# A change to a kernel

A Trainium2 kernel in Tile for eight cores. Each change is traced through the code before it is run; then its result is given, and at the end why.

## The inputs

From the reference program:

~~~python
D_MODEL = 1024
BATCH = 1
SEQ = 512
DEPTH = 2
MLA_HEADS = 8
MLA_Q_LORA = 256
MLA_KV_LORA = 128
MLA_NOPE = 64
MLA_ROPE = 32
MLA_V = 64
MLA_WIDTH = MLA_HEADS * MLA_V
DIFF_HEADS = 4
DIFF_HEAD_DIM = 64
DIFF_WIDTH = DIFF_HEADS * 2 * DIFF_HEAD_DIM
DIFF_ROT = DIFF_HEAD_DIM // 4
ROPE_THETA = 500000.0
Q_BLOCK = 128
DEEPNORM_ALPHA = (2 * DEPTH) ** 0.25
DEEPNORM_BETA = (8 * DEPTH) ** -0.25
LN_EPS = 1e-5
RMS_EPS = 1e-6
IN_SPLITS = (MLA_Q_LORA, MLA_KV_LORA, MLA_ROPE, MLA_WIDTH,
             DIFF_WIDTH, DIFF_WIDTH, DIFF_WIDTH, DIFF_WIDTH, 2 * D_MODEL)
IN_COLS = sum(IN_SPLITS)
kernel_name = "hybrid_mla_diffattn_gated_deepnorm"
_drawn_inputs = setup_float32
def setup_float32(seed: int = 0) -> dict:
    key = jax.random.key(0)
    ks = jax.random.split(key, 16)
    f32 = jnp.float32
    def nrm(k, shape, scale):
        return jax.random.normal(k, shape, f32) * scale
    return {
        "x": jax.random.normal(ks[0], (BATCH, SEQ, D_MODEL), f32),
        "w_in": nrm(ks[1], (DEPTH, D_MODEL, IN_COLS), D_MODEL ** -0.5),
        "g_q": 1.0 + nrm(ks[2], (DEPTH, MLA_Q_LORA), 0.02),
        "w_q_up": nrm(ks[3], (DEPTH, MLA_Q_LORA, MLA_HEADS * (MLA_NOPE + MLA_ROPE)), MLA_Q_LORA ** -0.5),
        "g_kv": 1.0 + nrm(ks[4], (DEPTH, MLA_KV_LORA), 0.02),
        "w_kv_up": nrm(ks[5], (DEPTH, MLA_KV_LORA, MLA_HEADS * (MLA_NOPE + MLA_V)), MLA_KV_LORA ** -0.5),
        "diff_lambda": nrm(ks[6], (DEPTH, 4, DIFF_HEAD_DIM), 0.1),
        "g_diff": 1.0 + nrm(ks[7], (DEPTH, 2 * DIFF_HEAD_DIM), 0.02),
        "w_branch_a": nrm(ks[8], (DEPTH, MLA_WIDTH, D_MODEL), MLA_WIDTH ** -0.5),
        "w_branch_b": nrm(ks[9], (DEPTH, DIFF_WIDTH, D_MODEL), DIFF_WIDTH ** -0.5),
        "b_merge": nrm(ks[10], (DEPTH, 2 * D_MODEL), 0.02),
        "w_out": nrm(ks[11], (DEPTH, D_MODEL, D_MODEL), D_MODEL ** -0.5 * DEEPNORM_BETA),
        "ln_gamma": 1.0 + nrm(ks[12], (DEPTH, D_MODEL), 0.02),
        "ln_beta": nrm(ks[13], (DEPTH, D_MODEL), 0.02),
    }
def setup_float32(seed=0):
    import zlib
    import numpy as np
    out = dict(_drawn_inputs(seed))
    spreads = {}
    factors = {'g_q': 8.0,
     'w_q_up': 3.677,
     'g_kv': 8.0,
     'w_kv_up': 3.32,
     'diff_lambda': 3.052,
     'g_diff': 8.0,
     'w_branch_a': 3.306,
     'b_merge': 8.0}
    for name, (base, spread) in spreads.items():
        noise = np.random.default_rng([zlib.crc32(name.encode()), seed]).standard_normal(out[name].shape)
        drawn = base * np.exp(spread * noise) if base else spread * noise
        out[name] = __import__('jax').numpy.asarray(drawn.astype(out[name].dtype))
    for name, factor in factors.items():
        out[name] = (out[name] * factor).astype(out[name].dtype)
    return out
def setup_inputs():
    return {k: jnp.asarray(v).astype(jnp.bfloat16) for k, v in setup_float32(0).items()}
~~~

## The kernel

This version passes the check below. Parts that the changes do not touch are left out, as marked.

~~~python
import math
import numpy as np
from concourse import mybir
import concourse.bass as bass
BF = mybir.dt.bfloat16
HF = mybir.dt.float16
F32 = mybir.dt.float32
AF = mybir.ActivationFunctionType
ALU = mybir.AluOpType
AX = mybir.AxisListType
# ... lines 11 to 17 stand in the diff
        "w_q_up": (None, None, c8),
        "w_kv_up": (None, None, c8),
    }
# ... lines 21 to 23 left out
def _tables():
    ang = _angles(16)
    cos, sin = np.cos(ang), np.sin(ang)
    tm = np.concatenate([cos.T, cos.T, sin.T, sin.T], axis=0) / math.sqrt(96.0)
# ... lines 28 to 30 left out
    cs = np.stack([np.concatenate([cos, cos]), np.concatenate([sin, sin])], axis=1)
    perm = np.zeros((128, 128), np.float32)
# ... lines 33 to 36 left out
    pair = np.zeros((128, 128), np.float32)
# ... lines 38 to 43 left out
    hmat = np.stack([eye, perm, eye * np.float32(ah), eye * (a4 - np.float32(ah))], axis=1).astype(np.float16)
    return tm.astype(np.float32), kr, cs.astype(np.float16), hmat, pair
def kernel(tc, ins, outs):
# ... lines 47 to 51 left out
    hm_d = nc.inline_tensor(hm_np, name="hm_d")
    pair_d = nc.inline_tensor(pair_np, name="pair_d")
    import ml_dtypes
    idb_d = nc.inline_tensor(np.eye(128).astype(ml_dtypes.bfloat16), name="idb_d")
    pid = nc.sync.partition_id()
    pid_v = nc.vector.partition_id()
# ... lines 58 to 63 stand in the diff
            tc.sbuf_pool(name="wts", bufs=1) as wp, \
# ... lines 65 to 73 stand in the diff
            return ps_a.tile([128, 512], F32, name="pA", tag="a")
        def pT(dt=HF):
            return ps_t.tile([128, 1024], dt, name="pT", tag="t")
        ld = nc.sync.dma_start
        chain = []
        def cld(out, in_):
            i = ld(out=out, in_=in_)
            if len(chain) >= DEPTH:
                tc.add_manual_dep(i.ins, chain[-DEPTH].ins.name, mybir.DependencyInfo(mybir.DependencyClass.Sync, mybir.DependencyReason.DATA), reason="paced load")
            chain.append(i)
            return i
        xall = cp.tile([128, 4, 1024], BF, name="xall", tag="big8")
# ... lines 86 to 92 stand in the diff
            for j in range(2):
                cld(out=wc[:, 4 * j:4 * j + 4, 0:416], in_=w_in[l, j * 512:(j + 1) * 512, 0:416].rearrange("(k p) c -> p k c", p=128))
        def load_mla(l):
            w = wp.tile([128, 2, 96], BF, name=f"wqraw{l}")
            ld(out=w[:], in_=ins["w_q_up"][l, :, :].rearrange("(k p) c -> p k c", p=128))
            wkv = wp.tile([128, 128], BF, name=f"wkv{l}")
            ld(out=wkv[:], in_=ins["w_kv_up"][l, :, :])
            return w, wkv
        def prep_mla(l, w):
            wq = wp.tile([128, 2, 128], BF, name=f"wq{l}")
            nc.gpsimd.tensor_copy(out=wq[:, :, 0:96], in_=w[:])
            nc.gpsimd.tensor_scalar_mul(out=wq[:, :, 96:112], in0=w[:, :, 80:96], scalar1=-1.0)
            nc.gpsimd.tensor_copy(out=wq[:, :, 112:128], in_=w[:, :, 64:80])
            return wq
        bases = (928, 1440, 1952, 2464)
        def load_d(l, j):
            w = wp.tile([128, 8, 128], BF, name=f"wd{j}", tag=f"wd{j}")
            cld(out=w[:], in_=w_in[l, :, bass.ds(hd * 128 + bases[j], 128)].rearrange("(k p) c -> p k c", p=128))
            return w
        def load_ga(l):
            wga = wp.tile([128, 8, 64], BF, name="wga", tag="wga")
# ... lines 114 to 199 stand in the diff
                for h in range(2):
                    nc.tensor.matmul(C[h * 64:(h + 1) * 64, 0:256], lhsT=lhs(k), rhs=wc[:, KO[k], h * 256:(h + 1) * 256], start=i == 0, stop=i == n - 1)
                i += 1
        def c_post(C, l, junk):
            ms = sp.tile([128, 1], F32, name="ms")
# ... lines 205 to 212 stand in the diff
            nc.vector.tensor_mul(out=rb[64:128, 0:16], in0=C[64:128, 144:160], in1=krt[64:128, 32:48])
            nc.vector.tensor_mul(out=rb[64:128, 16:32], in0=C[64:128, 128:144], in1=krt[64:128, 48:64])
            cl = sp.tile([128, 256], F32, name="cl")
# ... lines 216 to 222 left out
        def c_send(chl):
# ... lines 224 to 230 left out
            cg = sp.tile([128, 2, 2, 2, 512], HF, name="cg")
            with tc.collective(replica_groups=G8, shared_outs=[cg[:]], sems=1, stream="c") as cc:
                inc = cc.remote_dma_broadcast_einops(cg[:].rearrange("p s j g (r f) -> p (s j g) r f", r=8), csend[:], remote_sem=cc.sems[0], repeat="R p k f -> S p k R f")
                cc.wait_inc(cc.sems[0], inc, acquire=[cg[:]])
            return cg
        def a2a(dst, src, stream):
# ... lines 237 to 246 stand in the diff
        x1 = None
        for l in range(2):
            last = l == 1
            nv = 1 if last else 2
            junk = sp.tile([128, 512], F32, name="junk")
# ... lines 252 to 262 stand in the diff
            KD = pS()
# ... lines 264 to 281 stand in the diff
            nc.tensor.matmul(RQ[:, 0:256], lhsT=perm, rhs=qk[:, 0:256], start=True, stop=True)
            qkc = sp.tile([128, 768], HF, name="qkc")
            qks = sp.tile([128, 768], HF, name="qks")
            qkr = sp.tile([128, 768], HF, name="qkr")
            for sl in (slice(256, 768), slice(0, 256)):
                R = RK if sl.start else RQ
                ts = slice(0, 512) if sl.start else bass.ds(par_v * 256, 256)
# ... lines 289 to 297 stand in the diff
                nc.tensor.matmul(S[:], lhsT=qkr[ml, u * 128:(u + 1) * 128], rhs=qkr[ml, 256:768], start=True, stop=True)
                return S
# ... lines 300 to 308 stand in the diff
                nc.vector.reduce_max(nm[:], S[:], axis=AX.X, negate=True)
                P = pp.tile([128, 512], HF, name="P", tag="P")
                nc.scalar.activation(out=P[:], in_=S[:], func=AF.Exp, bias=nm[:], accum_out=rs)
                return P
            def trans(P, on_act):
                tps = pT()
                for k in range(4):
                    nc.tensor.transpose(tps[:, k * 128:(k + 1) * 128], P[:, k * 128:(k + 1) * 128], idh)
                PT = pp.tile([128, 4, 128], HF, name="PT", tag="PT")
                iv = tps[:, 0:512].rearrange("p (k f) -> p k f", k=4)
                if on_act:
                    nc.scalar.copy(out=PT[:], in_=iv)
# ... lines 321 to 385 stand in the diff
                for j in range(2):
                    nc.tensor.matmul(Q[:], lhsT=wq[:, j, :], rhs=cg[:, s, j, 0, :], start=i == 0, stop=i == 3)
                    i += 1
# ... lines 389 to 418 stand in the diff
                lexp = cp.tile([128, 4], F32, name="lexp")
                nc.scalar.activation(out=lexp[:], in_=lsum[:], func=AF.Exp)
# ... lines 421 to 505 stand in the diff
                nc.tensor.matmul(OUT[:], lhsT=hmat[:, 3, :], rhs=xo[:], start=False, stop=False)
            else:
# ... lines 508 to 527 stand in the diff
                load_c(1)
# ... lines 529 to 561 stand in the diff
                og = cp.tile([128, 8, 512], BF, name="og", tag="big8")
                with tc.collective(replica_groups=G8, shared_outs=[og[:]], sems=1, stream="o") as cc:
                    inc = cc.remote_dma_broadcast_einops(og[:], xf[:], remote_sem=cc.sems[0], repeat="R p f -> S p R f")
# ... lines 565 to 568 left out
            else:
                x1h = cp.tile([128, 512], HF, name="x1h")
                x1 = sp.tile([128, 512], F32, name="x1")
# ... lines 572 to 577 stand in the diff
                    for j in range(2):
                        nc.tensor.transpose(tx[:, j * 128:(j + 1) * 128], x1h[:, b * 256 + j * 128:b * 256 + (j + 1) * 128], idh)
                    ksl = slice(4 * b, 4 * b + 4)
                    nc.scalar.copy(out=xTown[0][:, ksl, :], in_=tx[:, 0:256].rearrange("p (k f) -> p k f", k=4))
                    with tc.collective(replica_groups=G8, shared_outs=[xT[:, ksl, :]], sems=1, stream=f"x{b}") as cc:
                        inc = cc.remote_dma_broadcast_einops(xT[:, ksl, :].rearrange("p k (r f) -> p k r f", r=8), xTown[0][:, ksl, :], remote_sem=cc.sems[0], repeat="R p k f -> S p k R f")
# ... lines 584 to 593 stand in the diff
~~~

## The check

Each version is built for the chip and then run in the instruction-level simulator with its race detector on. The run must end, and the outputs must be finite and agree with the reference within bounds. A version can fail by a data race, a semaphore race, a deadlock, NaN or inf, wrong values, a read of memory that it has not written, or a refusal by the build. The simulator fills memory that was never written with NaN and refuses most reads of bytes that still belong to an earlier tile. Tile gives a tile its slot at its first write; tiles of one tag take their slots in the order in which the code first writes them, while other ready work may be reordered; a deadlock over slots is found when the kernel is built.

## Change 1, to the kernel above

~~~diff
--- before.py
+++ after.py
@@ -11,7 +11,7 @@
 ROPE_THETA = 500000.0
 ALPHA = 4 ** 0.25
 G8 = [list(range(8))]
-DEPTH = 3
+DEPTH = 2
 def input_shard_spec():
     c8 = ("core_a", "core_b", "hbm")
     return {
@@ -58,6 +58,7 @@
     pid_t = nc.tensor.partition_id()
     par_v = pid_v % 2
     par_t = pid_t % 2
+    par_s = nc.scalar.partition_id() % 2
     hd = pid // 2
     w_in = ins["w_in"]
     with tc.sbuf_pool(name="const", bufs=1) as cp, \
@@ -65,9 +66,9 @@
             tc.sbuf_pool(name="wts2", bufs=2) as wp2, \
             tc.sbuf_pool(name="work", bufs=1) as sp, \
             tc.sbuf_pool(name="soft", bufs=3) as pp, \
-            tc.tile_pool(name="ps_s", bufs=3, space=bass.MemoryType.PSUM) as ps_s, \
+            tc.tile_pool(name="ps_s", bufs=4, space=bass.MemoryType.PSUM) as ps_s, \
             tc.tile_pool(name="ps_t", bufs=2, space=bass.MemoryType.PSUM) as ps_t, \
-            tc.tile_pool(name="ps_a", bufs=3, space=bass.MemoryType.PSUM) as ps_a:
+            tc.tile_pool(name="ps_a", bufs=2, space=bass.MemoryType.PSUM) as ps_a:
         def pS():
             return ps_s.tile([128, 512], F32, name="pS", tag="s")
         def pA():
@@ -86,7 +87,7 @@
         idb = cp.tile([128, 128], BF, name="idb")
         nc.scalar.dma_start(out=idb[:], in_=idb_d[:, :])
         for t in range(4):
-            (ld if t % 2 == 0 else nc.scalar.dma_start)(out=xall[:, t, :], in_=ins["x"][0, t * 128:(t + 1) * 128, :])
+            ld(out=xall[:, t, :], in_=ins["x"][0, t * 128:(t + 1) * 128, :])
         wc = wp.tile([128, 8, 512], BF, name="wc")
         nc.gpsimd.memset(wc[:, :, 416:512], 0.0)
         def load_c(l):
@@ -114,86 +115,92 @@
             cld(out=wga[:], in_=w_in[l, :, bass.ds(pid * 64 + 416, 64)].rearrange("(k p) c -> p k c", p=128))
             return wga
         def load_gates(l):
-            wg = wp.tile([128, 8, 2, 128], BF, name="wg", tag="wg")
+            wg = wp.tile([128, 8, 256], BF, name="wg", tag="wg")
             for j in range(2):
-                cld(out=wg[:, :, j, :], in_=w_in[l, :, bass.ds(pid * 128 + 2976 + j * 1024, 128)].rearrange("(k p) c -> p k c", p=128))
+                cld(out=wg[:, 4 * j:4 * j + 4, :], in_=w_in[l, j * 512:(j + 1) * 512, bass.ds(pid * 256 + 2976, 256)].rearrange("(k p) c -> p k c", p=128))
             return wg
         def load_branches(l):
             wbb = wp.tile([128, 4, 1024], BF, name="wbb", tag="wbb")
             for j in range(2):
                 cld(out=wbb[:, 2 * j:2 * j + 2, :], in_=ins["w_branch_b"][l, j * 256:(j + 1) * 256, :].rearrange("(h v) c -> v h c", v=128))
             wba = wp.tile([128, 8, 1024], BF, name="wba", tag="wba")
-            for h in range(2):
-                for j in range(2):
-                    cld(out=wba[h * 64:(h + 1) * 64, 4 * j:4 * j + 4], in_=ins["w_branch_a"][l, j * 256:(j + 1) * 256, :].rearrange("(h v) c -> v h c", v=64))
+            for j in range(2):
+                cld(out=wba[0:64, 4 * j:4 * j + 4], in_=ins["w_branch_a"][l, j * 256:(j + 1) * 256, :].rearrange("(h v) c -> v h c", v=64))
             return wba, wbb
         def load_out(l):
             wo = wp2.tile([128, 8, 1024], BF, name="wo", tag="wo")
-            for j in range(4):
-                cld(out=wo[:, 2 * j:2 * j + 2, :], in_=ins["w_out"][l, j * 256:(j + 1) * 256, :].rearrange("(k p) c -> p k c", p=128))
+            for j in range(8):
+                cld(out=wo[:, j, :], in_=ins["w_out"][l, j * 128:(j + 1) * 128, :])
             return wo
         load_c(0)
-        hmat = cp.tile([128, 4, 128], HF, name="hmat")
-        ld(out=hmat[:], in_=hm_d[:, :, :])
-        idh, perm = hmat[:, 0, :], hmat[:, 1, :]
+        cs = cp.tile([128, 2, 512], HF, name="cs")
+        nc.gpsimd.memset(cs[:, 0, :], 1.0)
+        nc.gpsimd.memset(cs[:, 1, :], 0.0)
+        wd = [None] * 4
+        wd[1] = load_d(0, 1)
         krt = cp.tile([128, 64], F32, name="krt")
         ld(out=krt[64:128, :], in_=kr_d[bass.ds(pid * 64, 64), :])
         gqk = cp.tile([128, 2, 256], BF, name="gqk")
         nc.gpsimd.memset(gqk[64:128, :, 128:256], 0.0)
         ld(out=gqk[0:64, :, :].rearrange("p l c -> p (l c)"), in_=ins["g_q"][:, :].rearrange("l c -> (l c)").partition_broadcast(64))
         ld(out=gqk[64:128, :, 0:128], in_=ins["g_kv"][:, :].rearrange("l c -> (l c)").partition_broadcast(64).rearrange("p (l c) -> p l c", l=2))
-        cs = cp.tile([128, 2, 512], HF, name="cs")
-        nc.gpsimd.memset(cs[:, 0, :], 1.0)
-        nc.gpsimd.memset(cs[:, 1, :], 0.0)
-        wd = [None] * 4
-        wd[1] = load_d(0, 1)
         wd[0] = load_d(0, 0)
+        hmat = cp.tile([128, 4, 128], HF, name="hmat")
+        ld(out=hmat[:], in_=hm_d[:, :, :])
+        idh, perm = hmat[:, 0, :], hmat[:, 1, :]
         for m in (0, 64):
             ld(out=cs[m:m + 16, :, :], in_=cs_d[:, :, :])
         wd[2] = load_d(0, 2)
+        wga = load_ga(0)
         mraw = [load_mla(0)]
         tm = cp.tile([128, 512], F32, name="tm")
         nc.gpsimd.memset(tm[0:64, :], 1.0 / math.sqrt(96.0))
         ld(out=tm[64:128, :], in_=tm_d[:, :])
-        wga = load_ga(0)
         wd[3] = load_d(0, 3)
+        bmr = cp.tile([128, 2, 2], BF, name="bmr")
+        for l in range(2):
+            ld(out=bmr[:, l, :], in_=ins["b_merge"][l, bass.ds(pid * 256, 256)].rearrange("(j p) -> p j", p=128))
+        wg = load_gates(0)
         dl = cp.tile([128, 2, 4, 64], BF, name="dl")
         ld(out=dl[:], in_=ins["diff_lambda"][:, :, :].rearrange("l a d -> (l a d)").partition_broadcast(128))
         gdr = cp.tile([128, 2, 128], BF, name="gdr")
         ld(out=gdr[:], in_=ins["g_diff"][:, :].rearrange("l d -> (l d)").partition_broadcast(128))
-        bmr = cp.tile([128, 4], BF, name="bmr")
-        for l in range(2):
-            for j in range(2):
-                ld(out=bmr[:, l * 2 + j:l * 2 + j + 1], in_=ins["b_merge"][l, bass.ds(pid * 128 + j * 1024, 128)].rearrange("(p o) -> p o", o=1))
-        wg = load_gates(0)
         mraw.append(load_mla(1))
         wba, wbb = load_branches(0)
         xo = cp.tile([128, 512], BF, name="xo")
         for h in range(2):
             ld(out=xo[h * 64:(h + 1) * 64, :], in_=ins["x"][0, bass.ds(pid * 64, 64), h * 512:(h + 1) * 512])
-        wo = load_out(0)
         pair = cp.tile([128, 128], F32, name="pair")
         ld(out=pair[:], in_=pair_d[:, :])
+        wo = load_out(0)
         lng = cp.tile([128, 2, 2, 512], BF, name="lng")
-        for l in range(2):
+        def load_ln(l):
             for i, nm in enumerate(("ln_gamma", "ln_beta")):
                 for h in range(2):
                     ld(out=lng[h * 64:(h + 1) * 64, l, i, :], in_=ins[nm][l, h * 512:(h + 1) * 512].partition_broadcast(64))
+        load_ln(0)
         negh = cp.tile([128, 2], F32, name="negh")
         nc.gpsimd.memset(negh[:], -0.5)
         ybs = [cp.tile([128, 8, 64], HF, name=f"ybs{l}") for l in range(2)]
         for l in range(2):
             nc.gpsimd.memset(ybs[l][:], 0.0)
+        wz = cp.tile([128, 512], BF, name="wz")
+        nc.vector.memset(wz[:], 0.0)
+        def warm(T, n, w=512):
+            for _ in range(n):
+                nc.tensor.matmul(T[:, 0:w], lhsT=wz[:, 0:128], rhs=wz[:, 0:w], start=True, stop=True)
+        order = tc.manual_schedule(engines={mybir.EngineType.PE})
+        order.__enter__()
+        C = pA()
+        warm(C, 6)
         xT = cp.tile([128, 8, 512], BF, name="xT0", tag="xTbig")
         for t in range(4):
             tp_ = pT(BF)
             for k in range(8):
                 nc.tensor.transpose(tp_[:, k * 128:(k + 1) * 128], xall[:, t, k * 128:(k + 1) * 128], idb[:])
             iv = tp_[:].rearrange("p (k f) -> p k f", k=8)
-            if t % 2 == 0:
-                nc.vector.tensor_copy(out=xT[:, :, t * 128:(t + 1) * 128], in_=iv)
-            else:
-                nc.scalar.copy(out=xT[:, :, t * 128:(t + 1) * 128], in_=iv)
+            nc.vector.tensor_copy(out=xT[:, :, t * 128:(t + 1) * 128], in_=iv)
+            warm(C, 2 if t < 3 else 6, 256)
         def c_mm(C, lhs, wc, KO, i0, n):
             i = i0
             for k in range(8):
@@ -205,8 +212,7 @@
             nc.scalar.activation(out=junk[0:64, 0:256], in_=C[0:64, 0:256], func=AF.Square, scale=1.0 / 16.0, accum_out=ms[0:64, :])
             nc.scalar.activation(out=junk[64:128, 0:128], in_=C[64:128, 0:128], func=AF.Square, scale=1.0 / math.sqrt(128.0), accum_out=ms[64:128, :])
             rstd = sp.tile([128, 1], F32, name="rstd")
-            nc.gpsimd.tensor_scalar_add(out=rstd[:], in0=ms[:], scalar1=1e-6)
-            nc.gpsimd.tensor_tensor(out=rstd[:], in0=rstd[:], in1=negh[:, 0:1], op=ALU.pow)
+            nc.gpsimd.tensor_scalar(out=rstd[:], in0=ms[:], scalar1=1e-6, scalar2=-0.5, op0=ALU.add, op1=ALU.pow)
             ra = sp.tile([128, 32], F32, name="ra")
             rb = sp.tile([128, 32], F32, name="rb")
             nc.vector.tensor_mul(out=ra[64:128, :], in0=C[64:128, 128:160], in1=krt[64:128, 0:32])
@@ -237,10 +243,7 @@
             with tc.collective(replica_groups=G8, shared_outs=[dst[:]], sems=1, stream=stream) as cc:
                 inc = cc.remote_dma_broadcast_einops(dst[:], src[:], remote_sem=cc.sems[0], rearrange="R P S F -> S P R F")
                 cc.wait_inc(cc.sems[0], inc, acquire=[dst[:]])
-        order = tc.manual_schedule(engines={mybir.EngineType.PE})
-        order.__enter__()
         KO = list(range(8))
-        C = pA()
         xTo0 = cp.tile([128, 8, 64], BF, name="xTo0")
         nc.vector.tensor_copy(out=xTo0[:], in_=xT[:, :, bass.ds(pid_v * 64, 64)])
         c_mm(C, lambda k: xTo0[:, k, :], wc, KO, 0, 8)
@@ -252,11 +255,9 @@
             wq_d, wk_d, wv_d, wgb = wd
             wraw, wkv = mraw[l]
             if l == 1:
-                C = pA()
                 for s in range(2):
                     c_mm(C, lambda k: xTown[s][:, k, :], wc, KO, 8 * s, 16)
             chl = c_post(C, l, junk)
-            wq = prep_mla(l, wraw)
             def xq(k, a=0, n=256):
                 return xT[:, k, bass.ds(par_t * 256 + a, n)]
             qk = sp.tile([128, 768], HF, name="qk")
@@ -264,18 +265,29 @@
             QD = pS()
             for hh in range(2):
                 for k in range(4 * hh, 4 * hh + 4):
-                    nc.tensor.matmul(KD[:], lhsT=wk_d[:, KO[k], :], rhs=xT[:, k, :], start=k == 0, stop=k == 7)
+                    kd_i = nc.tensor.matmul(KD[:], lhsT=wk_d[:, KO[k], :], rhs=xT[:, k, :], start=k == 0, stop=k == 7)
                 for k in range(4 * hh, 4 * hh + 4):
                     nc.tensor.matmul(QD[:, 0:256], lhsT=wq_d[:, KO[k], :], rhs=xq(k), start=k == 0, stop=k == 7)
             nc.scalar.copy(out=qk[:, 256:768], in_=KD[:])
-            nc.scalar.activation(out=qk[:, 0:256], in_=QD[:, 0:256], func=AF.Copy, scale=0.125)
+            nc.vector.tensor_scalar_mul(out=qk[:, 0:256], in0=QD[:, 0:256], scalar1=0.125)
+            if l == 1:
+                gate = kd_i
+                chain.clear()
+                wga = load_ga(1)
+                tc.add_manual_dep(chain[0].ins, gate.ins.name, mybir.DependencyInfo(mybir.DependencyClass.Sync, mybir.DependencyReason.DATA), reason="paced load")
+                wg = load_gates(1)
+                wgb = load_d(1, 3)
+                wba, wbb = load_branches(1)
+                load_ln(1)
+                wo = load_out(1)
             cg = c_send(chl)
-            VDp = pS()
+            VDp = pA()
             def vd_mm(ts):
                 for t in ts:
                     for k in range(8):
                         nc.tensor.matmul(VDp[:, t * 128:(t + 1) * 128], lhsT=xT[:, k, t * 128:(t + 1) * 128], rhs=wv_d[:, KO[k], :], start=k == 0, stop=k == 7)
-            vd_mm((0, 1))
+            if l == 1:
+                vd_mm((0,))
             RK = pS()
             nc.tensor.matmul(RK[:], lhsT=perm, rhs=qk[:, 256:768], start=True, stop=True)
             RQ = pS()
@@ -289,9 +301,8 @@
                 nc.vector.tensor_mul(out=qkc[:, sl], in0=qk[:, sl], in1=cs[:, 0, ts])
                 nc.vector.tensor_mul(out=qks[:, sl], in0=R[:, 0:sl.stop - sl.start], in1=cs[:, 1, ts])
                 nc.vector.tensor_add(out=qkr[:, sl], in0=qkc[:, sl], in1=qks[:, sl])
-            vd_mm((2, 3))
-            VD = sp.tile([128, 4, 128], HF, name="VD")
-            nc.scalar.copy(out=VD[:], in_=VDp[:].rearrange("p (t v) -> p t v", t=4))
+            vd_mm((0, 1) if l == 0 else (1, 2))
+            wq = prep_mla(l, wraw)
             def sd_mm(u, m):
                 S = pS()
                 ml = slice(m * 64, (m + 1) * 64)
@@ -300,9 +311,10 @@
             def sm_mm(t):
                 S = pS()
                 sl = slice(t * 128, (t + 1) * 128)
-                nc.tensor.matmul(S[:], lhsT=qh[:, sl], rhs=kh[:], start=True, stop=False)
-                nc.tensor.matmul(S[:], lhsT=qh[:, sl], rhs=kl[:], start=False, stop=False)
-                nc.tensor.matmul(S[:], lhsT=ql[:, sl], rhs=kh[:], start=False, stop=True)
+                nc.tensor.matmul(S[:], lhsT=qh[:, sl], rhs=kh[:], start=True, stop=last)
+                if not last:
+                    nc.tensor.matmul(S[:], lhsT=ql[:, sl], rhs=kh[:], start=False, stop=False)
+                    nc.tensor.matmul(S[:], lhsT=qh[:, sl], rhs=kl[:], start=False, stop=True)
                 return S
             def soft(S, rs):
                 nm = pp.tile([128, 1], F32, name="nm", tag="nm")
@@ -321,65 +333,68 @@
                 else:
                     nc.vector.tensor_copy(out=PT[:], in_=iv)
                 return PT
-            ds = sp.tile([128, 2, 2], F32, name="ds")
-            rs = sp.tile([128, 4], F32, name="rs")
-            ODs = [None, None]
-            def pv_d(PT, u, m):
-                if ODs[u] is None:
-                    ODs[u] = pA()
-                for k in range(4):
-                    nc.tensor.matmul(ODs[u][:, m * 128:(m + 1) * 128], lhsT=PT[:, k, :], rhs=VD[:, k, :], start=k == 0, stop=k == 3)
+            ds = [sp.tile([128, 2], F32, name=f"ds{u}") for u in range(2)]
+            rs = [sp.tile([128, 1], F32, name=f"rs{t}") for t in range(4)]
             gsa = sp.tile([128, 4, 64], F32, name="gsa")
             gsb = sp.tile([128, 2, 128], F32, name="gsb")
-            def ga_mm():
-                GA = pA()
+            def ga_mm(GA):
                 for t in range(4):
                     for k in range(8):
                         nc.tensor.matmul(GA[:, t * 64:(t + 1) * 64], lhsT=xT[:, k, t * 128:(t + 1) * 128], rhs=wga[:, KO[k], :], start=k == 0, stop=k == 7)
                 tga = sp.tile([128, 256], F32, name="tga")
                 nc.scalar.activation(out=tga[:], in_=GA[:, 0:256], func=AF.Tanh, scale=0.5)
                 nc.vector.scalar_tensor_tensor(out=gsa[:].rearrange("p t v -> p (t v)"), in0=tga[:], scalar=1.0, in1=GA[:, 0:256], op0=ALU.add, op1=ALU.mult)
-            def gb_mm():
-                GB = pA()
+            def gb_mm(GB):
                 for u in range(2):
                     for k in range(8):
-                        nc.tensor.matmul(GB[:, u * 128:(u + 1) * 128], lhsT=xq(k, u * 128, 128), rhs=wgb[:, KO[k], :], start=k == 0, stop=k == 7)
+                        nc.tensor.matmul(GB[:, 256 + u * 128:256 + (u + 1) * 128], lhsT=xq(k, u * 128, 128), rhs=wgb[:, KO[k], :], start=k == 0, stop=k == 7)
                 tgb = sp.tile([128, 256], F32, name="tgb")
-                nc.scalar.activation(out=tgb[:], in_=GB[:, 0:256], func=AF.Tanh, scale=0.5)
-                nc.vector.scalar_tensor_tensor(out=gsb[:].rearrange("p t v -> p (t v)"), in0=tgb[:], scalar=1.0, in1=GB[:, 0:256], op0=ALU.add, op1=ALU.mult)
+                nc.scalar.activation(out=tgb[:], in_=GB[:, 256:512], func=AF.Tanh, scale=0.5)
+                nc.vector.scalar_tensor_tensor(out=gsb[:].rearrange("p t v -> p (t v)"), in0=tgb[:], scalar=1.0, in1=GB[:, 256:512], op0=ALU.add, op1=ALU.mult)
                 for u in range(2):
                     nc.gpsimd.tensor_mul(out=gsb[:, u, :], in0=gsb[:, u, :], in1=gd[:, l, :])
             GD = HF if last else F32
             gts = sp.tile([128, 8, 2, 64], GD, name=f"gts{l}")
-            def gm_mm(j):
-                GM = pA()
-                for k in range(8):
-                    nc.tensor.matmul(GM[:], lhsT=wg[:, KO[k], j, :], rhs=xT[:, k, :], start=k == 0, stop=k == 7)
-                nc.scalar.activation(out=gts[:, :, j, :], in_=GM[:].rearrange("p (s f) -> p s f", s=8), func=AF.Tanh, scale=0.5, bias=bmh[:, l * 2 + j:l * 2 + j + 1])
+            def gm_mm(GM, j, ks):
+                for k in ks:
+                    nc.tensor.matmul(GM[:], lhsT=wg[:, KO[k], j * 128:(j + 1) * 128], rhs=xT[:, k, :], start=k == 0, stop=k == 7)
+            def gm_tanh(GM, j):
+                nc.scalar.activation(out=gts[:, :, j, :], in_=GM[:].rearrange("p (s f) -> p s f", s=8), func=AF.Tanh, scale=0.5, bias=bmh[:, l, j:j + 1])
             if l == 0:
-                bmh = cp.tile([128, 4], F32, name="bmh")
+                bmh = cp.tile([128, 2, 2], F32, name="bmh")
                 nc.gpsimd.tensor_scalar_mul(out=bmh[:], in0=bmr[:], scalar1=0.5)
-                lam_init = [0.8 - 0.6 * math.exp(-0.3 * l) for l in range(2)]
+                lam_init = [0.8 - 0.6 * math.exp(-0.3 * i) for i in range(2)]
                 lpr = cp.tile([128, 2, 2, 64], F32, name="lpr")
                 dlv = dl[:].rearrange("p l (a b) d -> p l a b d", b=2)
                 gd = cp.tile([128, 2, 128], F32, name="gd")
                 for i in range(2):
+                    nc.gpsimd.tensor_scalar_mul(out=gd[:, i, :], in0=gdr[:, i, :], scalar1=1.0 - lam_init[i])
                     nc.gpsimd.tensor_mul(out=lpr[:, i], in0=dlv[:, i, :, 0, :], in1=dlv[:, i, :, 1, :])
-                    nc.gpsimd.tensor_scalar_mul(out=gd[:, i, :], in0=gdr[:, i, :], scalar1=1.0 - lam_init[i])
                 nlam = cp.tile([128, 2], F32, name="nlam")
             Sd = [sd_mm(0, 0), sd_mm(0, 1)]
-            Pd = [soft(Sd[0], ds[:, 0, 0:1]), soft(Sd[1], ds[:, 1, 0:1])]
-            ga_mm()
+            Pd = [soft(Sd[0], ds[0][:, 0:1]), soft(Sd[1], ds[0][:, 1:2])]
+            vd_mm((2, 3) if l == 0 else (3,))
+            VD = sp.tile([128, 4, 128], HF, name="VD")
+            nc.scalar.copy(out=VD[:], in_=VDp[:].rearrange("p (t v) -> p t v", t=4))
             Sd.append(sd_mm(1, 0))
-            Pd.append(soft(Sd[2], ds[:, 0, 1:2]))
+            Pd.append(soft(Sd[2], ds[1][:, 0:1]))
+            Sd.append(sd_mm(1, 1))
+            Pd.append(soft(Sd[3], ds[1][:, 1:2]))
+            G = pA()
+            ga_mm(G)
+            OD = pA()
+            def pv_d(PT, u, m):
+                o = u * 256 + m * 128
+                for k in range(4):
+                    nc.tensor.matmul(OD[:, o:o + 128], lhsT=PT[:, k, :], rhs=VD[:, k, :], start=k == 0, stop=k == 3)
             PTd = [trans(Pd[0], False)]
-            gb_mm()
             PTd.append(trans(Pd[1], True))
+            gb_mm(G)
             pv_d(PTd[0], 0, 0)
-            Sd.append(sd_mm(1, 1))
-            Pd.append(soft(Sd[3], ds[:, 1, 1:2]))
             PTd.append(trans(Pd[2], False))
             pv_d(PTd[1], 0, 1)
+            PTd.append(trans(Pd[3], True))
+            pv_d(PTd[2], 1, 0)
             Q = pS()
             i = 0
             for s in range(2):
@@ -389,30 +404,34 @@
             K = pS()
             for s in range(2):
                 nc.tensor.matmul(K[0:64, :], lhsT=wkv[:, 0:64], rhs=cg[:, s, 0, 1, :], start=s == 0, stop=s == 1)
-            Vp = pA()
+            pv_d(PTd[3], 1, 1)
+            VO = pA()
             for t in range(4):
-                for s in range(2):
-                    nc.tensor.matmul(Vp[:, t * 64:(t + 1) * 64], lhsT=cg[:, s, 0, 1, t * 128:(t + 1) * 128], rhs=wkv[:, 64:128], start=s == 0, stop=s == 1)
+                for s in range(nv):
+                    nc.tensor.matmul(VO[:, t * 64:(t + 1) * 64], lhsT=cg[:, s, 0, 1, t * 128:(t + 1) * 128], rhs=wkv[:, 64:128], start=s == 0, stop=s == nv - 1)
             kh = sp.tile([128, 512], HF, name="kh")
-            kl = sp.tile([128, 512], HF, name="kl")
-            qf = sp.tile([128, 512], F32, name="qf")
             qh = sp.tile([128, 512], HF, name="qh")
-            ql = sp.tile([128, 512], HF, name="ql")
             nc.gpsimd.tensor_copy(out=kh[64:128, :], in_=cg[64:128, 0, 1, 1, :])
-            nc.gpsimd.tensor_copy(out=kl[64:128, :], in_=cg[64:128, 1, 1, 1, :])
-            nc.vector.tensor_mul(out=qf[:], in0=Q[:], in1=tm[:])
-            nc.scalar.copy(out=kh[0:64, :], in_=K[0:64, :])
-            nc.scalar.copy(out=qh[:], in_=qf[:])
-            nc.vector.tensor_sub(out=kl[0:64, :], in0=K[0:64, :], in1=kh[0:64, :])
-            nc.vector.tensor_sub(out=ql[:], in0=qf[:], in1=qh[:])
+            if last:
+                nc.vector.tensor_mul(out=qh[:], in0=Q[:], in1=tm[:])
+                nc.scalar.copy(out=kh[0:64, :], in_=K[0:64, :])
+            else:
+                kl = sp.tile([128, 512], HF, name="kl")
+                qf = sp.tile([128, 512], F32, name="qf")
+                ql = sp.tile([128, 512], HF, name="ql")
+                nc.vector.tensor_mul(out=qf[:], in0=Q[:], in1=tm[:])
+                nc.scalar.copy(out=kh[0:64, :], in_=K[0:64, :])
+                nc.scalar.copy(out=qh[:], in_=qf[:])
+                nc.vector.tensor_sub(out=ql[:], in0=qf[:], in1=qh[:])
+                nc.gpsimd.tensor_copy(out=kl[64:128, :], in_=cg[64:128, 1, 1, 1, :])
+                nc.vector.tensor_sub(out=kl[0:64, :], in0=K[0:64, :], in1=kh[0:64, :])
             V = sp.tile([128, 2, 256], HF, name="V")
-            nc.scalar.copy(out=V[:, 0, :], in_=Vp[:, 0:256])
+            nc.scalar.copy(out=V[:, 0, :], in_=VO[:, 0:256])
             if not last:
-                nc.vector.tensor_sub(out=V[:, 1, :], in0=Vp[:, 0:256], in1=V[:, 0, :])
-            PTd.append(trans(Pd[3], True))
-            pv_d(PTd[2], 1, 0)
-            gm_mm(0)
-            pv_d(PTd[3], 1, 1)
+                nc.vector.tensor_sub(out=V[:, 1, :], in0=VO[:, 0:256], in1=V[:, 0, :])
+            GM = pS()
+            gm_mm(GM, 0, range(8))
+            gm_tanh(GM, 0)
             if l == 0:
                 lsum = cp.tile([128, 4], F32, name="lsum")
                 nc.vector.reduce_sum(lsum[:], lpr[:].rearrange("p l a d -> p (l a) d"), axis=AX.X)
@@ -421,85 +440,86 @@
                 for i in range(2):
                     nc.vector.tensor_sub(out=nlam[:, i:i + 1], in0=lexp[:, 2 * i + 1:2 * i + 2], in1=lexp[:, 2 * i:2 * i + 1])
                     nc.vector.tensor_scalar_add(out=nlam[:, i:i + 1], in0=nlam[:, i:i + 1], scalar1=-lam_init[i])
-            dr = sp.tile([128, 2, 2], F32, name="dr")
-            nc.vector.reciprocal(dr[:], ds[:])
-            nc.vector.tensor_scalar_mul(out=dr[:, 1, :], in0=dr[:, 1, :], scalar1=nlam[:, l:l + 1])
             ob = sp.tile([128, 2, 128], F32, name="ob")
-            obm = sp.tile([128, 2], F32, name="obm")
-            for u in range(2):
-                o2 = sp.tile([128, 128], F32, name="o2", tag="o2")
-                nc.scalar.activation(out=o2[:], in_=ODs[u][:, 128:256], func=AF.Copy, scale=dr[:, 1, u:u + 1])
-                nc.vector.scalar_tensor_tensor(out=ob[:, u, :], in0=ODs[u][:, 0:128], scalar=dr[:, 0, u:u + 1], in1=o2[:], op0=ALU.mult, op1=ALU.add)
-                nc.scalar.activation(out=junk[:, 0:128], in_=ob[:, u, :], func=AF.Square, scale=1.0 / math.sqrt(128.0), accum_out=obm[:, u:u + 1])
-            obr = sp.tile([128, 2], F32, name="obr")
-            nc.gpsimd.tensor_scalar_add(out=obr[:], in0=obm[:], scalar1=1e-5)
-            nc.gpsimd.tensor_tensor(out=obr[:], in0=obr[:], in1=negh[:], op=ALU.pow)
             yb = sp.tile([128, 2, 128], HF, name="yb")
             for u in range(2):
-                nc.vector.scalar_tensor_tensor(out=yb[:, u, :], in0=ob[:, u, :], scalar=obr[:, u:u + 1], in1=gsb[:, u, :], op0=ALU.mult, op1=ALU.mult)
-            O = pA()
+                dr = sp.tile([128, 2], F32, name=f"dr{u}")
+                nc.vector.reciprocal(dr[:], ds[u][:])
+                nc.vector.tensor_scalar_mul(out=dr[:, 1:2], in0=dr[:, 1:2], scalar1=nlam[:, l:l + 1])
+                o2 = sp.tile([128, 128], F32, name=f"o2{u}")
+                nc.scalar.activation(out=o2[:], in_=OD[:, u * 256 + 128:u * 256 + 256], func=AF.Copy, scale=dr[:, 1:2])
+                nc.vector.scalar_tensor_tensor(out=ob[:, u, :], in0=OD[:, u * 256:u * 256 + 128], scalar=dr[:, 0:1], in1=o2[:], op0=ALU.mult, op1=ALU.add)
+                obm = sp.tile([128, 1], F32, name=f"obm{u}")
+                nc.scalar.activation(out=junk[:, 0:128], in_=ob[:, u, :], func=AF.Square, scale=1.0 / math.sqrt(128.0), accum_out=obm[:])
+                obr = sp.tile([128, 1], F32, name=f"obr{u}")
+                nc.gpsimd.tensor_scalar(out=obr[:], in0=obm[:], scalar1=1e-5, scalar2=-0.5, op0=ALU.add, op1=ALU.pow)
+                nc.vector.scalar_tensor_tensor(out=yb[:, u, :], in0=ob[:, u, :], scalar=obr[:], in1=gsb[:, u, :], op0=ALU.mult, op1=ALU.mult)
             def pv_m(PT, t):
                 i = 0
                 for k in range(4):
                     for s in range(nv):
-                        nc.tensor.matmul(O[:, t * 64:(t + 1) * 64], lhsT=PT[:, k, :], rhs=V[:, s, k * 64:(k + 1) * 64], start=i == 0, stop=i == 4 * nv - 1)
+                        nc.tensor.matmul(VO[:, 256 + t * 64:256 + (t + 1) * 64], lhsT=PT[:, k, :], rhs=V[:, s, k * 64:(k + 1) * 64], start=i == 0, stop=i == 4 * nv - 1)
                         i += 1
-            rr = sp.tile([128, 4], F32, name="rr")
-            y = sp.tile([128, 4, 64], F32, name="y")
-            yhl = sp.tile([128, 4, 2, 64], HF, name="yhl")
+            yhl = [sp.tile([128, 2, 64], HF, name=f"yhl{t}") for t in range(4)]
+            YP = 64 * nv
             tya = [None]
             def y_out(t):
-                nc.vector.reciprocal(rr[:, t:t + 1], rs[:, t:t + 1])
-                nc.vector.scalar_tensor_tensor(out=y[:, t, :], in0=O[:, t * 64:(t + 1) * 64], scalar=rr[:, t:t + 1], in1=gsa[:, t, :], op0=ALU.mult, op1=ALU.mult)
-                nc.vector.tensor_copy(out=yhl[:, t, 0, :], in_=y[:, t, :])
-                nc.vector.tensor_sub(out=yhl[:, t, 1, :], in0=y[:, t, :], in1=yhl[:, t, 0, :])
+                rr = sp.tile([128, 1], F32, name=f"rr{t}")
+                nc.vector.reciprocal(rr[:], rs[t][:])
+                Ot = VO[:, 256 + t * 64:256 + (t + 1) * 64]
+                if last:
+                    nc.vector.scalar_tensor_tensor(out=yhl[t][:, 0, :], in0=Ot, scalar=rr[:], in1=gsa[:, t, :], op0=ALU.mult, op1=ALU.mult)
+                else:
+                    y = sp.tile([128, 64], F32, name=f"y{t}")
+                    nc.vector.scalar_tensor_tensor(out=y[:], in0=Ot, scalar=rr[:], in1=gsa[:, t, :], op0=ALU.mult, op1=ALU.mult)
+                    nc.vector.tensor_copy(out=yhl[t][:, 0, :], in_=y[:])
+                    nc.vector.tensor_sub(out=yhl[t][:, 1, :], in0=y[:], in1=yhl[t][:, 0, :])
             def y_tr(t):
                 if tya[0] is None:
                     tya[0] = pT()
-                nc.tensor.transpose(tya[0][:, t * 128:(t + 1) * 128], yhl[:, t].rearrange("p s v -> p (s v)"), idh)
-            Sm = [sm_mm(0), sm_mm(1)]
-            Pm = [soft(Sm[0], rs[:, 0:1]), soft(Sm[1], rs[:, 1:2])]
-            gm_mm(1)
+                nc.tensor.transpose(tya[0][0:YP, t * 128:(t + 1) * 128], yhl[t][:].rearrange("p s v -> p (s v)")[:, 0:YP], idh)
+            Sm = [sm_mm(0), sm_mm(1), sm_mm(2)]
+            Pm = [soft(Sm[t], rs[t][:]) for t in range(3)]
+            PTm = [trans(Pm[0], True)]
+            Sm.append(sm_mm(3))
+            Pm.append(soft(Sm[3], rs[3][:]))
+            GM = pS()
+            gm_mm(GM, 1, range(4))
+            PTm.append(trans(Pm[1], False))
+            pv_m(PTm[0], 0)
+            y_out(0)
+            gm_mm(GM, 1, range(4, 8))
+            gm_tanh(GM, 1)
             gtg = sp.tile([128, 8, 2, 64], GD, name=f"gtg{l}")
             with tc.collective(replica_groups=G8, shared_outs=[gtg[:]], sems=1, stream="g") as cc:
                 inc = cc.remote_dma_broadcast_einops(gtg[:].rearrange("p r j f -> p r (j f)"), gts[:].rearrange("p s j f -> p s (j f)"), remote_sem=cc.sems[0], rearrange="R P S F -> S P R F")
                 cc.wait_inc(cc.sems[0], inc, acquire=[gtg[:]])
-            Sm.append(sm_mm(2))
-            Pm.append(soft(Sm[2], rs[:, 2:3]))
-            PTm = [trans(Pm[0], True)]
-            tyb = pT()
-            for u in range(2):
-                nc.tensor.transpose(tyb[:, u * 128:(u + 1) * 128], yb[:, u, :], idh)
-            nc.vector.tensor_copy(out=ybs[l][:, bass.ds(par_v * 4, 4), :], in_=tyb[:, 0:256].rearrange("p (s f) -> p s f", s=4))
-            ybg = cp.tile([128, 8, 64], HF, name="ybg", tag="ybg")
-            a2a(ybg, ybs[l], "yb")
-            Sm.append(sm_mm(3))
-            Pm.append(soft(Sm[3], rs[:, 3:4]))
-            PTm.append(trans(Pm[1], False))
-            pv_m(PTm[0], 0)
-            y_out(0)
             PTm.append(trans(Pm[2], True))
             pv_m(PTm[1], 1)
             y_out(1)
             PTm.append(trans(Pm[3], False))
             pv_m(PTm[2], 2)
             y_out(2)
+            y_tr(0)
+            y_tr(1)
+            yas = sp.tile([YP, 8, 64], HF, name=f"yas{l}")
+            nc.scalar.copy(out=yas[:, 0:4, :], in_=tya[0][0:YP, 0:256].rearrange("p (s f) -> p s f", s=4))
             pv_m(PTm[3], 3)
             y_out(3)
-            for t in range(4):
-                y_tr(t)
-            yas = sp.tile([128, 8, 64], HF, name="yas")
-            nc.vector.tensor_copy(out=yas[:], in_=tya[0][:, 0:512].rearrange("p (s f) -> p s f", s=8))
-            yag = cp.tile([128, 8, 64], HF, name="yag", tag="yag")
+            y_tr(2)
+            y_tr(3)
+            nc.vector.tensor_copy(out=yas[:, 4:8, :], in_=tya[0][0:YP, 256:512].rearrange("p (s f) -> p s f", s=4))
+            yag = cp.tile([YP, 8, 64], HF, name=f"yag{l}")
             a2a(yag, yas, "ya")
-            ybo = sp.tile([128, 4, 64], HF, name="ybo")
-            nc.vector.tensor_copy(out=ybo[:], in_=ybg[:].rearrange("p (h q) f -> p h q f", q=2)[:, :, bass.ds(pid_v // 4, 1), :].rearrange("p h q f -> p h (q f)"))
-            ZB = pS()
-            for d in range(8):
-                for h in range(4):
-                    nc.tensor.matmul(ZB[:, d * 64:(d + 1) * 64], lhsT=wbb[:, h, d * 128:(d + 1) * 128], rhs=ybo[:, h, :], start=h == 0, stop=h == 3)
-            mb = sp.tile([128, 8, 64], F32, name="mb")
-            nc.vector.scalar_tensor_tensor(out=mb[:], in0=gtg[:, :, 1, :], scalar=1.0, in1=ZB[:].rearrange("p (d f) -> p d f", d=8), op0=ALU.add, op1=ALU.mult)
+            tyb = pT()
+            for u in range(2):
+                nc.tensor.transpose(tyb[:, u * 128:(u + 1) * 128], yb[:, u, :], idh)
+            nc.scalar.copy(out=ybs[l][:, bass.ds(par_s * 4, 4), :], in_=tyb[:, 0:256].rearrange("p (s f) -> p s f", s=4))
+            ybg = cp.tile([128, 8, 64], HF, name="ybg", tag="ybg")
+            a2a(ybg, ybs[l], "yb")
+            if not last:
+                for h in range(0, 8, 2):
+                    nc.vector.tensor_copy(out=wba[64:128, h:h + 2, :], in_=wba[0:64, h:h + 2, :])
             OUT = pA()
             if l == 0:
                 nc.tensor.matmul(OUT[:], lhsT=hmat[:, 2, :], rhs=xo[:], start=True, stop=False)
@@ -508,20 +528,35 @@
                 nc.tensor.matmul(OUT[:], lhsT=hmat[:, 2, :], rhs=x1h[:], start=True, stop=False)
                 nc.tensor.matmul(OUT[:], lhsT=hmat[:, 2, :], rhs=x1l[:], start=False, stop=False)
                 nc.tensor.matmul(OUT[:], lhsT=hmat[:, 3, :], rhs=x1h[:], start=False, stop=False)
+            ZB = pS()
+            warm(ZB, 6)
+            mb = sp.tile([128, 8, 64], F32, name="mb")
             ma = sp.tile([128, 8, 64], F32, name="ma")
             mh = sp.tile([128, 8, 64], HF, name="mh")
-            mm = sp.tile([128, 8, 64], F32, name="mm")
-            ml = sp.tile([128, 8, 64], HF, name="ml")
-            for b in range(2):
-                ZA = pS()
+            gf = gtg[:].rearrange("p r j f -> p (r j) f")
+            ZA = [None, None]
+            def za_mm(b):
+                ZA[b] = pS()
                 for d in range(4):
                     c0 = (4 * b + d) * 128
                     for r in range(8):
-                        nc.tensor.matmul(ZA[:, d * 64:(d + 1) * 64], lhsT=wba[:, r, c0:c0 + 128], rhs=yag[:, r, :], start=r == 0, stop=r == 7)
+                        nc.tensor.matmul(ZA[b][:, d * 64:(d + 1) * 64], lhsT=wba[0:YP, r, c0:c0 + 128], rhs=yag[:, r, :], start=r == 0, stop=r == 7)
                 bs = slice(4 * b, 4 * b + 4)
-                nc.vector.scalar_tensor_tensor(out=ma[:, bs, :], in0=gtg[:, bs, 0, :], scalar=1.0, in1=ZA[:, 0:256].rearrange("p (d f) -> p d f", d=4), op0=ALU.add, op1=ALU.mult)
+                nc.vector.scalar_tensor_tensor(out=ma[:, bs, :], in0=gf[:, bs, :], scalar=1.0, in1=ZA[b][:, 0:256].rearrange("p (d f) -> p d f", d=4), op0=ALU.add, op1=ALU.mult)
+            za_mm(0)
+            za_mm(1)
+            ybo = sp.tile([128, 4, 64], HF, name="ybo")
+            nc.vector.tensor_copy(out=ybo[:], in_=ybg[:].rearrange("p (h q) f -> p h q f", q=2)[:, :, bass.ds(pid_v // 4, 1), :].rearrange("p h q f -> p h (q f)"))
+            for b in range(2):
+                for d in range(4 * b, 4 * b + 4):
+                    for h in range(4):
+                        nc.tensor.matmul(ZB[:, d * 64:(d + 1) * 64], lhsT=wbb[:, h, d * 128:(d + 1) * 128], rhs=ybo[:, h, :], start=h == 0, stop=h == 3)
+                bs = slice(4 * b, 4 * b + 4)
+                nc.vector.scalar_tensor_tensor(out=mb[:, bs, :], in0=gf[:, 8 + 4 * b:12 + 4 * b, :], scalar=1.0, in1=ZB[:, b * 256:(b + 1) * 256].rearrange("p (d f) -> p d f", d=4), op0=ALU.add, op1=ALU.mult)
                 nc.vector.tensor_add(out=mh[:, bs, :], in0=ma[:, bs, :], in1=mb[:, bs, :])
             if not last:
+                mm = sp.tile([128, 8, 64], F32, name="mm")
+                ml = sp.tile([128, 8, 64], HF, name="ml")
                 nc.vector.tensor_add(out=mm[:], in0=ma[:], in1=mb[:])
                 nc.vector.tensor_sub(out=ml[:], in0=mm[:], in1=mh[:])
             if l == 0:
@@ -529,33 +564,30 @@
                 wd1 = [None] * 4
                 for j in (1, 0, 2):
                     wd1[j] = load_d(1, j)
-                wga1 = load_ga(1)
-                wd1[3] = load_d(1, 3)
-                wg1 = load_gates(1)
-                wba1, wbb1 = load_branches(1)
-                wo1 = load_out(1)
             i = 0
             for s in range(nv):
                 for r in range(8):
                     for h in range(2):
-                        nc.tensor.matmul(OUT[h * 64:(h + 1) * 64, :], lhsT=(mh, ml)[s][:, r, :], rhs=wo[:, r, h * 512:(h + 1) * 512], start=False, stop=i == 8 * nv - 1)
+                        nc.tensor.matmul(OUT[h * 64:(h + 1) * 64, :], lhsT=(mh, ml)[s][:, r, :] if nv == 2 else mh[:, r, :], rhs=wo[:, r, h * 512:(h + 1) * 512], start=False, stop=i == 8 * nv - 1)
                     i += 1
-            st = sp.tile([128, 2], F32, name="st")
-            nc.vector.reduce_sum(st[:, 0:1], OUT[:], axis=AX.X)
-            nc.scalar.activation(out=junk[:], in_=OUT[:], func=AF.Square, accum_out=st[:, 1:2])
             SP = pS()
-            nc.tensor.matmul(SP[:, 0:2], lhsT=pair[:], rhs=st[:], start=True, stop=True)
-            mu = sp.tile([128, 2], F32, name="mu")
-            nc.vector.tensor_copy(out=mu[:], in_=SP[:, 0:2])
+            warm(SP, 2)
+            st = [sp.tile([128, 1], F32, name=f"st{i}") for i in range(2)]
+            nc.vector.reduce_sum(st[0][:], OUT[:], axis=AX.X)
+            nc.scalar.activation(out=junk[:], in_=OUT[:], func=AF.Square, accum_out=st[1][:])
+            for i in range(2):
+                nc.tensor.matmul(SP[:, i:i + 1], lhsT=pair[:], rhs=st[i][:], start=True, stop=True)
+            mu = sp.tile([128, 1], F32, name="mu")
             var = sp.tile([128, 2], F32, name="var")
-            nc.vector.tensor_mul(out=var[:, 0:1], in0=mu[:, 0:1], in1=mu[:, 0:1])
-            nc.vector.scalar_tensor_tensor(out=var[:, 1:2], in0=mu[:, 1:2], scalar=16e-5, in1=var[:, 0:1], op0=ALU.add, op1=ALU.subtract)
+            nc.vector.tensor_copy(out=mu[:], in_=SP[:, 0:1])
+            nc.vector.tensor_mul(out=var[:, 0:1], in0=mu[:], in1=mu[:])
+            nc.vector.scalar_tensor_tensor(out=var[:, 1:2], in0=SP[:, 1:2], scalar=16e-5, in1=var[:, 0:1], op0=ALU.add, op1=ALU.subtract)
             rst = sp.tile([128, 1], F32, name="rst")
             nc.gpsimd.tensor_tensor(out=rst[:], in0=var[:, 1:2], in1=negh[:, 0:1], op=ALU.pow)
             zc = sp.tile([128, 512], F32, name="zc")
             halves = [slice(0, 256), slice(256, 512)]
             for hs in halves:
-                nc.vector.scalar_tensor_tensor(out=zc[:, hs], in0=OUT[:, hs], scalar=mu[:, 0:1], in1=lng[:, l, 0, hs], op0=ALU.subtract, op1=ALU.mult)
+                nc.vector.scalar_tensor_tensor(out=zc[:, hs], in0=OUT[:, hs], scalar=mu[:], in1=lng[:, l, 0, hs], op0=ALU.subtract, op1=ALU.mult)
             if last:
                 xf = sp.tile([128, 512], BF, name="xf")
                 nc.vector.scalar_tensor_tensor(out=xf[:], in0=zc[:], scalar=rst[:], in1=lng[:, l, 1, :], op0=ALU.mult, op1=ALU.add)
@@ -572,6 +604,8 @@
                 x1l = cp.tile([128, 512], HF, name="x1l")
                 xTown = [cp.tile([128, 8, 64], HF, name=f"xTo1{s}") for s in range(2)]
                 xT = cp.tile([128, 8, 512], HF, name="xT1", tag="xTbig")
+                C = pA()
+                warm(C, 6)
                 for b, hs in enumerate(halves):
                     nc.vector.scalar_tensor_tensor(out=x1h[:, hs], in0=zc[:, hs], scalar=rst[:], in1=lng[:, l, 1, hs], op0=ALU.mult, op1=ALU.add)
                     tx = pT()
@@ -584,10 +618,11 @@
                         cc.wait_inc(cc.sems[0], inc, acquire=[xT[:, ksl, :]])
                 nc.vector.scalar_tensor_tensor(out=x1[:], in0=zc[:], scalar=rst[:], in1=lng[:, l, 1, :], op0=ALU.mult, op1=ALU.add)
                 nc.vector.tensor_sub(out=x1l[:], in0=x1[:], in1=x1h[:])
+                warm(C, 3)
                 tx = pT()
                 for j in range(4):
                     nc.tensor.transpose(tx[:, j * 128:(j + 1) * 128], x1l[:, j * 128:(j + 1) * 128], idh)
                 nc.scalar.copy(out=xTown[1][:], in_=tx[:, 0:512].rearrange("p (k f) -> p k f", k=8))
                 KO = [(k % 2) * 4 + k // 2 for k in range(8)]
-                wd, wga, wg, wba, wbb, wo = wd1, wga1, wg1, wba1, wbb1, wo1
+                wd = wd1
         order.__exit__(None, None, None)
~~~

### Trace

1. The hunks in order.
 - `DEPTH` goes from 3 to 2 (load pacing). `par_s` is a new ACT-side value. Pools: `ps_s` 3→4, `ps_a` 3→2, `ps_t` stays 2.
 - The `x` loads all go on sync. `wg` becomes `[128,8,256]` with columns from `pid*256+2976`. `wba` is loaded into partitions 0:64 only. `wo` comes in eight pieces.
 - Loads are reordered, `bmr` is `[128,2,2]`, and `load_ln(l)` is split by layer. `wz`/`warm` are new and PE manual order starts earlier.
 - `c_post`/`obr` use one two-op `tensor_scalar`. Part of the layer-1 loads now stands after `gate` in the text, and `load_ga(1)` depends on it. `VDp` moves to tag `a`.
 - GA/GB share `G`, the four diff outputs share `OD`, V and O share `VO`. The last layer drops low parts (`kl`, `ql`, `V[:,1]`, `yhl[..1]`, `ml`).
 - `yag`/`yas` have `YP` partitions, ZA precedes ZB, and `st`, `mu`, `SP` are split.

2. PSUM total: 4 + 2 + 2 tiles. `pS`/`pA` are 512×4 = 2048 bytes and `pT` is 1024×2 = 2048 bytes. Eight banks, exactly the eight that the Trainium skill's PSUM page gives.

3. Can tag `a` with two slots lock up under the fixed PE order? First writes in layer 0: C, VDp, G, OD, VO, OUT, then C for layer 1.
 - G waits for C, whose readers are in `c_post` and need only earlier work.
 - OD waits for VDp. `nc.scalar.copy(out=VD[:], ...)` reads it after `vd_mm((2, 3))`, which precedes `ga_mm(G)` on PE.
 - VO waits for G. `gb_mm(G)` and its tanh/stt come before VO's first matmul.
 - OUT waits for OD, read through `o2` and `ob`; these need `ds`, `nlam` and `pv_d(PTd[3],1,1)`, whose PE work is all earlier.
 - Layer-1 C waits for VO, last read in `y_out(3)`. Layer-1 VDp waits for OUT, last read by the `zc` lines. No cycle.

4. Tag `s`, four slots. Layer 0: KD0 QD1 RK2 RQ3, Sd0–3 in 0–3, Q0 K1 GM2, Sm0 in 3, Sm1 in 0, Sm2 in 1, Sm3 in 2, GM' in 3, ZB0 ZA0 in 1, ZA1 in 2, SP3.
 - Sm2 takes K's slot: K's readers (`kh`, `kl`) are already required by Sm0.
 - Sm3 takes GM's slot, freed by `gm_tanh(GM, 0)`. GM' takes Sm0's slot, freed by its exp.
 - ZA1 needs Sm3's exp, and `trans(Pm[3])` needed that earlier on PE. Closed.

5. Pool `soft` has three bufs, but four `Pd` are now written before any transpose in the text. Does the fourth block? `P` number 4 needs Pd[0] released by `trans(Pd[0], False)`. On PE, between `sd_mm(1, 1)` and that transpose stands only `ga_mm(G)`, which needs no Pd[3]. Only PE is manually ordered, so the ACT exp for Sd3 becomes ready after the transposes. Its PSUM slot is next needed by Sm0, later still. `PT` number 4 needs PTd[0], consumed by `pv_d(PTd[0], 0, 0)` before `trans(Pd[2])`. Later, Pm[3] is written after `trans(Pm[0])`, and PTm[3] after `pv_m(PTm[0], 0)`.

6. Shared banks and `start`. A `start` clears bits across the whole bank on the quadrants its output touches, so of two groups open at once in one bank and quadrant that both use `start`, the earlier would lose its partial sum at its next matmul.
 - `pv_d` completes k=0..3 per call. `ga_mm` closes each t and `gb_mm` each u.
 - V closes each t before any `pv_m`, and each `pv_m` call closes its own group.
 - `GM'` is split into k 0–3 and 4–7, but only VO's bank and a transpose bank are written between. Data of closed groups survives a bit clear.
 - `SP[:, 0:1]` and `SP[:, 1:2]` are single matmuls.
 PE writing beside a DVE/ACT read of the same bank (VO at `y_out(0)` against `pv_m(PTm[1], 1)`) is ordered by Tile's same-bank tracking.

7. `warm` writes. `wz` is filled by `nc.vector.memset(wz[:], 0.0)` first. `C`, `ZB` and `SP` get zeros, then real groups begin with `start` true (`i == 0`, `h == 0`), so nothing adds on. In c_mm the two h halves sit in different quadrants, hence independent bits.

8. Gate columns. Core r holds columns 256r..256r+255; `j` selects 128 of them, so the global block is 2r+j. `gf` flattens `(r j)`: blocks 0–7 are branch a and 8–15 branch b. `gf[:, bs]` for b=0 is 0–3, b=1 is 4–7; `8 + 4 * b:12 + 4 * b` gives 8–11 and 12–15. `bmr` uses `pid*256` with `(j p) -> p j`, and `bias=bmh[:, l, j:j + 1]` agrees.

9. Half-loaded `wba`. Layer 0 has YP = 128 and reads partitions 64:128, written by `wba[64:128, h:h + 2, :]` copies for h = 0, 2, 4, 6: all eight heads, before `za_mm`. Layer 1 has YP = 64 and reads `wba[0:YP]` only. `yas`, `yag` and `tya[0][0:YP]` agree. The transpose takes `[:, 0:YP]`, so unwritten `yhl[t][:, 1, :]` is never read in layer 1.

10. Other low parts in layer 1: `sm_mm` uses `stop=last` with only qh·kh. `V` has s = 0 alone, and `nv` bounds both VO loops. `ml` is selected only when `nv == 2`. OUT's last index is i = 7 = 8·1−1.

11. Layer-1 loads: `wd1[3]` stays None, so `wgb` unpacks None, but `wgb = load_d(1, 3)` replaces it before `gb_mm`. `wga`, `wg`, `wba`, `wbb`, `wo` are rebound before use. `chain.clear()` empties the list, so `load_ga(1)` has no pacing partner and takes the `gate` dependency. `gate` is a KD matmul needing xT and `wd1[1]`, loaded in layer 0; it needs none of the gated loads. `lng` layer 1 is written before its late reads.

12. Operands. GpSimd `tensor_scalar` reads SBUF `ms`/`obm` and no PSUM. `par_s` drives an ACT instruction, so the value belongs to the issuing engine. The single-PSUM-input rule for VectorE holds in `var`, `ob`, `ma`, `mb`, `y`.

13. Is the lost precision enough to fail? Layer-1 logits have a spread of some hundreds, and one fp16 rounding of q and k gives about 0.1 of logit error. With 512 keys the top two are usually far apart, so few rows move, and nothing follows but the output. Layer 0, whose error feeds layer 1, keeps both parts; it only reorders its three products. The bounds are not printed, so this stays the residual doubt.

14. Forecast: no lock, unwritten read or index mismatch was found. The riskiest new access is the read of `wba[0:YP]` at YP = 128, closed by the four vector copies in layer 0. The remaining risk is value tolerance in layer 1. A pass is expected.

Verdict before the run: it passes the check (chance of passing: 77 in 100).

### Result

The version was refused by the build.

~~~text
AssertionError: tensor_scalar on nc.gpsimd: op0=add and op1=pow must each be one of bypass, add, subtract, mult, max, min, is_equal, is_gt, is_ge, is_le, is_lt, the Pool engine's TENSOR_SCALAR op set (neuron-cc: NCC_IXCG966 "Instruction engine check failed (Pool)"; a bit-vector op pair is a Vector-engine-only form there, NCC_IBIR766). not_equal and the bit-vector ops run on nc.vector.tensor_scalar; divide, pow, mod and abs_max on neither engine's tensor_scalar
~~~

## Trying a fix

The build names a `tensor_scalar` on `nc.gpsimd` with `op0=add` and `op1=pow`, and lists the pairs that the Pool engine takes; `pow` is not among them, and the message rules it out for either engine's `tensor_scalar`. Step 12 checked only where the operands lie, not the op set. Two printed lines carry the pair: the `rstd` line in `c_post`, with 1e-6, and the `obr` line in the loop over `u`, with 1e-5. Both came with the diff, which fused an add and a `tensor_tensor` power by `negh`. The repair has to give the same (x + eps) ** -0.5 in legal forms: `tensor_scalar_add`, then `tensor_tensor` with `negh[:, 0:1]`, the form the passing version ran and `rst` still uses. Moving the fused form to VectorE would be refused too. The per-`u` split of `obm` and `obr` stays.

~~~diff
--- before.py
+++ after.py
@@ -213,5 +213,6 @@
             nc.scalar.activation(out=junk[64:128, 0:128], in_=C[64:128, 0:128], func=AF.Square, scale=1.0 / math.sqrt(128.0), accum_out=ms[64:128, :])
             rstd = sp.tile([128, 1], F32, name="rstd")
-            nc.gpsimd.tensor_scalar(out=rstd[:], in0=ms[:], scalar1=1e-6, scalar2=-0.5, op0=ALU.add, op1=ALU.pow)
+            nc.gpsimd.tensor_scalar_add(out=rstd[:], in0=ms[:], scalar1=1e-6)
+            nc.gpsimd.tensor_tensor(out=rstd[:], in0=rstd[:], in1=negh[:, 0:1], op=ALU.pow)
             ra = sp.tile([128, 32], F32, name="ra")
             rb = sp.tile([128, 32], F32, name="rb")
@@ -453,5 +454,6 @@
                 nc.scalar.activation(out=junk[:, 0:128], in_=ob[:, u, :], func=AF.Square, scale=1.0 / math.sqrt(128.0), accum_out=obm[:])
                 obr = sp.tile([128, 1], F32, name=f"obr{u}")
-                nc.gpsimd.tensor_scalar(out=obr[:], in0=obm[:], scalar1=1e-5, scalar2=-0.5, op0=ALU.add, op1=ALU.pow)
+                nc.gpsimd.tensor_scalar_add(out=obr[:], in0=obm[:], scalar1=1e-5)
+                nc.gpsimd.tensor_tensor(out=obr[:], in0=obr[:], in1=negh[:, 0:1], op=ALU.pow)
                 nc.vector.scalar_tensor_tensor(out=yb[:, u, :], in0=ob[:, u, :], scalar=obr[:], in1=gsb[:, u, :], op0=ALU.mult, op1=ALU.mult)
             def pv_m(PT, t):
~~~

Both fused pairs are gone, and `negh` is filled with -0.5 before either use, so the refusal should not recur. The patch adds no tile and no space. The refusal came at build time, so everything later is untried: the slot order in PSUM and in the pool `soft`, where four `Pd` share three slots, and layer 1 with its low parts dropped. Those leave a moderate risk of a second fault. Chance of passing: 74 in 100.

The patched version passed the check.

The run confirms that the refusal is gone and that the whole version, with its changed slots and layer-1 precision, passes the check; the patched version was not run on a chip. The patch cures the fault and gives up only the fusion into one instruction at each of the two places. Two phrases in the text before the patch need a correction: the message lists single ops, of which `op0` and `op1` must each be one, not pairs; and `rst` uses only the `tensor_tensor` power, without `tensor_scalar_add`.

## Why change 1 failed

The deciding rule comes from the message: each op of a Pool `tensor_scalar` must belong to that instruction's own set, and `pow` does not. Before the change, the power ran as a `tensor_tensor`, with -0.5 read from the constant tile `negh`; `obr` did so once over both columns with `negh[:]`. That kept the power out of `tensor_scalar` and the arithmetic, (x + eps)^-0.5, the same.

On a chip. The build refuses this version, so no program exists and nothing reaches a chip.

The trace in hindsight. Step 12 stopped short; its sentence is true but incomplete. It says "GpSimd `tensor_scalar` reads SBUF `ms`/`obm` and no PSUM", and so checked the memory but not whether `op1=ALU.pow` is legal in that instruction on that engine. The printed code gave a reason to ask: the removed lines kept the addition and the power apart, and the kernel fills `negh` only to pass -0.5 as a tensor. The change itself keeps `nc.gpsimd.tensor_tensor(out=rst[:], ..., op=ALU.pow)` for `rst`. That hints at the rule without stating it.

Step 1 lists `V[:,1]` and `ml` among the low parts that the change drops in the last layer, but the kernel before the change already skipped both there under `if not last:`. The slot counts of steps 3, 4 and 5 and their conclusions agree with the run of the patched version, which met no deadlock. The doubt about tolerance in step 13 was not what the failing build reached, and the patched version stayed within the bounds. Step 14 was false where it called value tolerance "The remaining risk": the legality of the fused op pair was unchecked, and the expected pass did not come.

To carry over. When a change fuses two instructions into one two-op `tensor_scalar`, check each op against that engine's set for that instruction; an op accepted in `tensor_tensor` on `nc.gpsimd`, here `pow`, may be refused there.
